# A change to a kernel

A Trainium2 kernel in Tile. Each change is traced through the code before it is run; then its result is given, and at the end why.

## The inputs

From the reference program:

~~~python
D_MODEL = 1024
BATCH = 1
SEQ = 512
DEPTH = 1
GRID_W = 64
CTX_LEN = 256
N_MIXERS = 2
N_A_LAYERS = (DEPTH + N_MIXERS - 1) // N_MIXERS
N_B_LAYERS = DEPTH // N_MIXERS
POOL_WINDOWS = (2, 4, 8, 16)
POOL_GROUPS = 4
POOL_GROUP_DIM = D_MODEL // POOL_GROUPS
NA_HEADS = 16
NA_HEAD_DIM = D_MODEL // NA_HEADS
WIN_H = 8
WIN_W = 16
COL_BAND = 2 * WIN_W
D_FF = 2816
CONV_W = 3
ADA_CHUNKS = 6
EPS = 1e-6
NEG_INF = -1e30
DEPTH_2 = 2
CHUNK = 64
Q_BLOCK = 128
N_HEADS = 16
HEAD_DIM = 64
D_ATT = N_HEADS * HEAD_DIM
SSM_GROUP = 16
D_SSM = D_MODEL
N_GROUPS = D_SSM // SSM_GROUP
STATE = 64
_FF_RAW = -(-8 * D_MODEL // 3)
D_FF_2 = -(-_FF_RAW // 256) * 256
N_FOX = (DEPTH_2 + 1) // 2
N_S5 = DEPTH_2 // 2
DT_MIN = 1e-3
DT_MAX = 1e-1
_drawn_inputs = setup_inputs
def setup_inputs(seed=0):
    out = dict(first_inputs(seed))
    for name, value in second_inputs(seed + 1).items():
        if name != "x":
            out[name + "_2"] = value
    return out
def setup_inputs(seed=0):
    import zlib
    import numpy as np
    out = dict(_drawn_inputs(seed))
    spreads = {}
    factors = {'ffn_conv_b': 3.846,
     'fox_q_gain_2': 4.061,
     'fox_k_gain_2': 4.102,
     's5_lam_re_2': 200.0,
     'mix_post_gain_2': 2.757,
     'ffn_post_gain_2': 3.717,
     's5_log_dt_2': 37.28,
     's5_lam_im_2': 34.456,
     's5_b_re_2': 48.048,
     's5_b_im_2': 48.224,
     's5_c_re_2': 48.864,
     's5_c_im_2': 48.12}
    for name, (base, spread) in spreads.items():
        noise = np.random.default_rng([zlib.crc32(name.encode()), seed]).standard_normal(out[name].shape)
        drawn = base * np.exp(spread * noise) if base else spread * noise
        out[name] = jnp.asarray(drawn.astype(out[name].dtype))
    for name, factor in factors.items():
        out[name] = (out[name] * factor).astype(out[name].dtype)
    return out
~~~

## The kernel

This version passes the check below. Parts that the changes do not touch are left out, as marked.

~~~python
from contextlib import ExitStack
import numpy as np
import concourse.bass as bass
import concourse.tile as tile
from concourse import mybir
from concourse._compat import with_exitstack
F32 = mybir.dt.float32
F32R = mybir.dt.float32r
I32 = mybir.dt.int32
AF = mybir.ActivationFunctionType
ALU = mybir.AluOpType
PSUM = bass.MemoryType.PSUM
S = 512
D = 1024
KD = 8
# ... lines 16 to 18 left out
NW = 8
RAW = 3
NSLOT = 51
HALF = 256
# ... lines 23 to 31 left out
class Weights:
    def __init__(self, k, units):
        self.k, self.units = k, units
        self.nd = self.np = self.ng = self.freed = 0
        self.raw, self.ready = [], []
        self.limit = len(units)
    def dma(self):
        while self.nd < min(len(self.units), self.limit) and self.nd - self.np < RAW:
            ap = self.units[self.nd]
            t = self.k.wp.tile([128, 1024], F32, name="raw", tag="raw", bufs=RAW)
            t = t[:, :ap.shape[1]]
            self.k.nc.sync.dma_start(t, ap)
            self.raw.append(t)
            self.nd += 1
    def prep(self):
# ... lines 47 to 50 left out
        hi = self.k.wp.tile([128, 1024], F32R, name="whi", tag="whi", bufs=NW)[:, :n]
        lo = self.k.wp.tile([128, 1024], F32R, name="wlo", tag="wlo", bufs=NW)[:, :n]
        nc.scalar.activation(hi, t, AF.Copy)
        nc.vector.tensor_tensor(lo, t, hi.bitcast(F32), op=ALU.subtract)
# ... lines 55 to 57 left out
    def fill(self):
        while self.np < min(len(self.units), self.limit, self.freed + NW):
            self.prep()
# ... lines 61 to 68 left out
class Kern:
    def __init__(self, ctx, tc, a):
        self.tc, self.nc, self.a, self.ctx = tc, tc.nc, a, ctx
        nc = self.nc
        self.cp = ctx.enter_context(tc.tile_pool(name="cp", bufs=1))
        self.wp = ctx.enter_context(tc.tile_pool(name="wp", bufs=1))
        self.xp = ctx.enter_context(tc.tile_pool(name="xp", bufs=1))
        self.pp = ctx.enter_context(tc.tile_pool(name="pp", bufs=8, space=PSUM))
        self.sp = None
        self.dram = ctx.enter_context(tc.tile_pool(name="dr", bufs=1, space=bass.MemoryType.DRAM))
        self.bg = []
    def ps(self, name="ps"):
        return self.pp.tile([128, 512], F32, name=name, tag="ps", bufs=8)
    def s(self, name="s", dt=F32):
        return self.sp.tile([128, 512], dt, name=name, tag="s")
    def small(self, shape, name, dt=F32, bufs=2):
        return self.cp.tile(shape, dt, name=name, tag=name, bufs=bufs)
    def col(self, name, i):
        if name == "g2p":
            return self.g2p[:, i:i + 1]
        o, w = _COLS[name]
        assert i < w
        return self.cols[:, o + i:o + i + 1]
    def cslice(self, name):
        o, w = _COLS[name]
        return self.cols[:, o:o + w]
# ... lines 95 to 99 left out
    def split(self, src, hi, lo):
        self.nc.scalar.activation(hi, src, AF.Copy)
        self.nc.vector.tensor_tensor(lo, src, hi.bitcast(F32), op=ALU.subtract)
    def consts(self):
# ... lines 104 to 108 left out
        self.ones = self.cp.tile([128, 2], F32, name="ones")
# ... lines 110 to 116 left out
    def sums(self, ps, ssq, tts):
        for t in tts:
            self.nc.tensor.matmul(ps[:, t:t + 1], ssq[:, t * 128:(t + 1) * 128], self.ones[:, 0:1],
                                  start=True, stop=True)
    def rsqrt(self, src, n, out, mean, eps):
# ... lines 122 to 126 left out
        ts, tt, stt = nc.vector.tensor_scalar, nc.vector.tensor_tensor, nc.vector.scalar_tensor_tensor
# ... lines 128 to 148 left out
    def boundary(self, fin, post, pre, nxt):
# ... lines 150 to 153 left out
        ssq = self.s("ssq")
        H = (slice(0, HALF), slice(HALF, S))
        def evac(m, h, ps):
            c = slice(0, S) if h is None else H[h]
            pc = slice(0, S) if h is None else slice(0, HALF)
# ... lines 159 to 171 left out
        last = list(range(KD - sk, KD))
# ... lines 173 to 177 left out
        sps = self.ps("sums")
        bps = self.ps("bc")
# ... lines 180 to 200 left out
        ssq2 = self.s("ssq2")
        if nxt is not None:
            nxt.begin()
            uh = [self.s("uh", F32R) for _ in range(KD)]
            ul = [self.s("ul", F32R) for _ in range(KD)]
# ... lines 206 to 269 left out
        self.sums(sp2, ssq2, (0, 1, 2, 3))
        rs = self.small([128, 4], "rs")
# ... lines 272 to 274 left out
    def rs_bc(self, rs):
# ... lines 276 to 278 left out
        self.nc.scalar.activation(t, p, AF.Copy)
        return t
class FFN:
# ... lines 282 to 285 left out
    def begin(self):
        k = self.k
        self.gu = [k.w.get() for _ in range(4)]
        self.gp = [k.ps("grp") for _ in range(4)]
    def group(self, kk, h):
        c = slice(0, S) if h is None else (slice(0, HALF), slice(HALF, S))[h]
        uh, ul = self.u
        for (wh, wl), p in zip(self.gu, self.gp):
            w = slice(kk * 128, (kk + 1) * 128)
            self.k.mm3(p[:, c], wh[:, w], wl[:, w], uh[kk][:, c], ul[kk][:, c], kk == 0, kk == KD - 1)
    def up(self, wu, p):
        uh, ul = self.u
        for kk in range(KD):
            w = slice(kk * 128, (kk + 1) * 128)
            self.k.mm3(p, wu[0][:, w], wu[1][:, w], uh[kk], ul[kk], kk == 0, kk == KD - 1)
    def evac(self, m, pg, pv, quick):
        k, nc = self.k, self.k.nc
        h = k.s("h")
        if self.conv:
            acc = []
            for j, p in ((0, pg), (22, pv)):
                t = k.s("cv")
                nc.scalar.activation(t, p, AF.Identity, bias=k.col("conv_b", j + m),
                                     scale=k.col("conv_w", 44 + j + m))
                nc.vector.scalar_tensor_tensor(t[:, 1:S], p[:, 0:S - 1], k.col("conv_w", j + m), t[:, 1:S],
                                               op0=ALU.mult, op1=ALU.add)
                nc.vector.scalar_tensor_tensor(t[:, 0:S - 1], p[:, 1:S], k.col("conv_w", 88 + j + m),
                                               t[:, 0:S - 1], op0=ALU.mult, op1=ALU.add)
                acc.append(t)
            g = k.s("gl")
            nc.scalar.activation(g, acc[0], AF.Gelu_apprx_tanh)
            v = acc[1]
        else:
# ... lines 319 to 321 left out
            nc.scalar.activation(g, t, AF.Silu)
# ... lines 323 to 326 left out
        k.split(h, hh, hl)
        self.h.append((hh, hl))
    def dthunk(self, w, p, j, c, n):
        def f():
            hh, hl = self.h[j]
            ws = slice(j * 128, (j + 1) * 128)
            self.k.mm3(p, w[0][:, ws], w[1][:, ws], hh[:, c], hl[:, c], j == 0, j == n - 1)
        return f
    def run(self):
# ... lines 336 to 338 left out
        for part, n in enumerate(PARTS):
# ... lines 340 to 346 left out
            for i, m in enumerate(ms):
# ... lines 348 to 352 left out
                pend.append((m, pg, pv))
# ... lines 354 to 360 left out
            y = [k.s("yp") for _ in range(KD)] if part == 0 else self.y
            def yev(mm, p):
                if part == 0:
                    nc.scalar.activation(y[mm], p, AF.Copy)
# ... lines 365 to 368 left out
            p0, p1 = k.ps("py"), k.ps("py")
            c = slice(0, S)
# ... lines 371 to 376 left out
            for mm in range(2, KD):
                w = k.w.get()
                p = k.ps("py")
                for j in range(n):
                    self.dthunk(w, p, j, c, n)()
                yev(mm, p)
            self.y = y
        self.skew = 4
        self.fw = {}
    def thunks(self, m, h, p):
        k = self.k
        if m not in self.fw:
            self.fw[m] = k.w.get()
        n = PARTS[-1]
        c = slice(0, S) if h is None else (slice(0, HALF), slice(HALF, S))[h]
        pc = slice(0, S) if h is None else slice(0, HALF)
        return [self.dthunk(self.fw[m], p[:, pc], j, c, n) for j in range(n)]
    def retire(self, m):
        if m < KD - self.skew:
            self.k.w.retire(1)
        elif m == KD - 1:
            self.k.w.retire(self.skew)
    def fin(self):
        return Fin(self)
class Fin:
    def __init__(self, f):
        self.f, self.skew, self.y = f, f.skew, f.y
    def psum(self, m):
        return self.f.k.ps()
    def thunks(self, m, h, p):
        return self.f.thunks(m, h, p)
    def retire(self, m):
        self.f.retire(m)
    def evac(self, y, c, ps, pc):
        self.f.k.nc.vector.tensor_tensor(y[:, c], y[:, c], ps[:, pc], op=ALU.add)
# ... lines 412 to 656 stand in the diff
        self.skew, self.y = 4, None
        self.w, self.p, self.done = {}, {}, {}
    def psum(self, m):
        if m not in self.p:
            self.p[m] = self.k.ps("po")
        return self.p[m]
    def mv(self, t, h):
        if not self.perm:
            return t if h is None else t[:, h * HALF:(h + 1) * HALF]
        if h is None:
            return t
        return t.rearrange("p (t j) -> p t j", t=8)[:, :, h * 32:(h + 1) * 32]
    def thunks(self, m, h, p, n=KD):
        if m not in self.w:
            self.w[m] = self.k.w.get()
        wh, wl = self.w[m]
        out = p if h is None else p[:, 0:HALF]
        def f(kk):
            ws = slice(kk * 128, (kk + 1) * 128)
            zh, zl = self.z[kk]
            self.k.mm3(out, wh[:, ws], wl[:, ws], self.mv(zh, h), self.mv(zl, h), kk == 0, kk == KD - 1)
        n0 = self.done.get(m, 0) if h is None else 0
        r = [lambda kk=kk: f(kk) for kk in range(n0, n)]
        if h is None:
            self.done[m] = n
        return r
    def retire(self, m):
        if m < KD - self.skew:
            self.k.w.retire(1)
        elif m == KD - 1:
            self.k.w.retire(self.skew)
    def evac(self, y, c, ps, pc):
        if self.perm:
            nj = (pc.stop - pc.start) // 8
            o = y[:, c].rearrange("p (j t) -> p j t", t=8)
            i = ps[:, pc].rearrange("p (t j) -> p j t", j=nj)
            self.k.nc.scalar.activation(o, i, AF.Copy)
        else:
            self.k.nc.scalar.activation(y[:, c], ps[:, pc], AF.Copy)
class Fox:
# ... lines 697 to 699 left out
    def begin(self):
        k = self.k
        self.gu = [k.w.get() for _ in range(4)]
        self.gp = [k.ps("grp") for _ in range(4)]
    def group(self, kk, h):
        uh, ul = self.u
        mm = self.k.nc.tensor.matmul
        for t in ((0, 1), (2, 3))[h] if h is not None else range(4):
            tc = slice(t * 128, (t + 1) * 128)
            for c in range(2):
                wh, wl = self.gu[2 * c + kk // 4]
                ws = slice((kk % 4) * 256, (kk % 4 + 1) * 256)
                out = self.gp[t][:, c * 256:(c + 1) * 256]
                first, last = kk == 0, kk == KD - 1
                mm(out, uh[kk][:, tc], wh[:, ws], start=first and c == 0, stop=False, skip_group_check=True)
                mm(out, uh[kk][:, tc], wl[:, ws], start=False, stop=False, skip_group_check=True)
                mm(out, ul[kk][:, tc], wh[:, ws], start=False, stop=last, skip_group_check=True)
# ... lines 717 to 722 left out
    def tok(self, us, t, out, n=256):
        uh, ul = self.u
        tc = slice(t * 128, (t + 1) * 128)
        for kk in range(KD):
            rh, rl = self.wslice(us, kk, n)
            self.k.mm3(out, uh[kk][:, tc], ul[kk][:, tc], rh, rl, kk == 0, kk == KD - 1)
    def chunk(self, nu, ev, n=256):
        st = {}
        def f(t):
            k = self.k
            if t == 0:
                st["u"] = [k.w.get() for _ in range(nu)]
            if n > 256:
                p = k.ps("pc")
                self.tok(st["u"], t, p[:, 0:n], n)
                ev(t, p)
            else:
                if t % 2 == 0:
                    st["p"] = k.ps("pc")
# ... lines 742 to 749 left out
    def qk_ev(self, pr):
        k, nc = self.k, self.k.nc
        def ev(t, p):
            if t == 0:
                self.qr[pr] = [k.s("qr") for _ in range(2)]
            o = self.qr[pr][t // 2][:, (t % 2) * 256:(t % 2 + 1) * 256]
            nc.scalar.activation(o, p, AF.Copy, scale=self.rs[:, t:t + 1])
# ... lines 757 to 759 left out
    def qk_norm(self, pr):
        k, nc = self.k, self.k.nc
        ss = k.small([128, 16], "qss", bufs=2)
        r = k.small([128, 16], "qrn", bufs=2)
# ... lines 764 to 771 left out
        for i in range(2):
            v = qr[i].rearrange("p (a d) -> p a d", d=64)
            nc.vector.tensor_tensor(v, v, r[:, 8 * i:8 * i + 8, None].to_broadcast([128, 8, 64]), op=ALU.mult)
    def qk_tr(self, pr):
        k, nc = self.k, self.k.nc
        qr = self.qr.pop(pr)
        out = []
        for j in range(2):
# ... lines 780 to 783 left out
            hi, lo = k.s("qkh", F32R), k.s("qkl", F32R)
            g = (self.qg8 if j == 0 else k.col("kg", 0))
            nc.scalar.activation(hi, p, AF.Copy, scale=g)
            nc.vector.scalar_tensor_tensor(lo, p, g, hi.bitcast(F32), op0=ALU.mult, op1=ALU.subtract)
            out += [hi, lo]
        self.qkT[pr] = out
    def v_ev(self, qd):
        k, nc = self.k, self.k.nc
        def ev(t, p):
            if t == 0:
                self.v[qd] = [k.s("v") for _ in range(2)]
            o = self.v[qd][t // 2][:, (t % 2) * 256:(t % 2 + 1) * 256]
            nc.scalar.activation(o, p[:, 0:256], AF.Copy, scale=self.rs[:, t:t + 1])
# ... lines 797 to 810 left out
        nc.scalar.activation(e, e, AF.Exp, scale=-1.0)
        nc.scalar.activation(l, e, AF.Ln, bias=k.ones[0:16, 0:1])
        nc.vector.tensor_tensor(z, z, l, op=ALU.subtract)
        on = k.s("fo")[0:16, :]
        nc.gpsimd.memset(on, 1.0)
        c = k.s("fc")[0:16, :]
        nc.vector.tensor_tensor_scan(c, on, z, 0.0, op0=ALU.mult, op1=ALU.add)
        nc.scalar.activation(e, c, AF.Copy, scale=-1.0)
# ... lines 819 to 825 left out
    SEG = ((0, 0, 128), (0, 128, 384), (1, 0, 384), (2, 0, 512))
# ... lines 827 to 840 left out
        self.bias[h] = b3
    def sc(self, h):
# ... lines 843 to 859 left out
        bias = self.bias.pop(h)
        for b in range(4):
# ... lines 862 to 864 left out
            nc.vector.tensor_tensor_reduce(out=s3[i][:, c0:c1], in0=p3[i][:, o:o + n], in1=bias[i][:, c0:c1],
                                           op0=ALU.add, op1=ALU.max, scale=1.0, scalar=-3.0e38,
                                           accum_out=mx[:, b:b + 1])
            nc.vector.tensor_scalar(nm[:, b:b + 1], mx[:, b:b + 1], -1.0, None, op0=ALU.mult)
            nc.scalar.activation(s3[i][:, c0:c1], s3[i][:, c0:c1], AF.Exp, bias=nm[:, b:b + 1],
                                 accum_out=rsum[:, b:b + 1])
# ... lines 871 to 876 left out
    def tr(self, h):
        k, nc = self.k, self.k.nc
        s3 = self.p.pop(h)
        ps = [k.ps("ptr") for _ in range(3)]
        pt = [k.s("pT") for _ in range(3)]
        for j in range(4):
            i, o = ((0, 0), (1, 0), (2, 0), (1, 384))[j]
            for b in range(j, 4):
                si, c0, _ = self.SEG[b]
# ... lines 886 to 929 left out
    def og_tr(self, g):
        k, nc = self.k, self.k.nc
        og = self.og.pop(g)
        for f in range(2):
# ... lines 934 to 937 left out
            hi, lo = k.s("ogh", F32R), k.s("ogl", F32R)
# ... lines 939 to 942 left out
        self.qr, self.qkT, self.v, self.ck, self.bias = {}, {}, {}, {}, {}
# ... lines 944 to 1014 left out
class S5Prep:
# ... lines 1016 to 1022 left out
        self.first = [self.init0, self.init1, self.init2]
        self.todo = [lambda i=i: self.piece(i) for i in range(18)]
        self.st, self.bc = {}, {}
# ... lines 1026 to 1079 left out
        nc.scalar.activation(sn, sn, AF.Sin, scale=-1.0, bias=self.hpi)
# ... lines 1081 to 1087 left out
    def init2(self):
        k, nc = self.k, self.k.nc
        tt = nc.vector.tensor_tensor
# ... lines 1091 to 1095 left out
        tt(t[1], lre, lre, op=ALU.mult)
        tt(t[2], lim, lim, op=ALU.mult)
        tt(t[1], t[1], t[2], op=ALU.add)
        nc.vector.reciprocal(t[1], t[1])
        tt(t[2], nre, lre, op=ALU.mult)
        tt(t[3], aim, lim, op=ALU.mult)
        tt(t[2], t[2], t[3], op=ALU.add)
        tt(self.zr, t[2], t[1], op=ALU.mult)
        tt(t[2], aim, lre, op=ALU.mult)
        tt(t[3], nre, lim, op=ALU.mult)
        tt(t[2], t[2], t[3], op=ALU.subtract)
        tt(self.zi, t[2], t[1], op=ALU.mult)
    def elem(self, i):
# ... lines 1109 to 1115 left out
        ar, ai = wc[:, 0:256], wc[:, 256:512]
        bc = self.bc.pop(i)
# ... lines 1118 to 1141 left out
        g(q(ar), bb(br), n8(0), op=ALU.mult)
        g(q(t4), bb(bi), n8(1), op=ALU.mult)
        g(ar, ar, t4, op=ALU.subtract)
# ... lines 1145 to 1155 left out
    def mats(self, i):
# ... lines 1157 to 1162 left out
        for h in range(2):
            hr = slice(64 * h, 64 * h + 64)
            for ri, c in ((0, cr), (1, ci)):
                src = c[hr].rearrange("p (r x) -> p r x", r=2)[:, :, 16:144]
# ... lines 1167 to 1175 left out
        ks = k.s("s5ks")[0:16, :].rearrange("p (r h x) -> p r h x", r=2, h=2)
# ... lines 1177 to 1184 left out
        ks = ks.rearrange("p r h x -> p (r h) x")
# ... lines 1186 to 1191 left out
class S5:
# ... lines 1193 to 1232 left out
    def sv(self, m):
# ... lines 1234 to 1247 left out
        tt, gt = nc.vector.tensor_tensor, nc.gpsimd.tensor_tensor
        ar, ai, br, bi = a[:, 0:256], a[:, 256:512], b[:, 0:256], b[:, 256:512]
        tt(ar, vr, c, op=ALU.mult)
        tt(br, vi, s, op=ALU.mult)
        tt(ai, vi, c, op=ALU.mult)
        tt(bi, vr, s, op=ALU.mult)
        tt(ar, ar, br, op=ALU.add)
        tt(ai, ai, bi, op=ALU.subtract)
        nc.vector.tensor_tensor_scan(br, d0, ar, 0.0, op0=ALU.mult, op1=ALU.add)
# ... lines 1257 to 1263 left out
        gt(ar, br, c, op=ALU.mult)
        gt(ai, br, s, op=ALU.mult)
        tt(w1, bi, s, op=ALU.mult)
        tt(w2, bi, c, op=ALU.mult)
# ... lines 1268 to 1294 left out
    def gelu(self, m):
# ... lines 1296 to 1298 left out
        hi, lo = k.s("yh", F32R), k.s("yl", F32R)
# ... lines 1300 to 1303 left out
        for kk in ks:
# ... lines 1305 to 1307 left out
    def glu_ev(self, m, p):
# ... lines 1309 to 1312 left out
        nc.scalar.activation(t, p, AF.Tanh, scale=0.5)
        nc.vector.scalar_tensor_tensor(t, t, 1.0, y, op0=ALU.add, op1=ALU.mult)
        hi, lo = k.s("zh", F32R), k.s("zl", F32R)
        nc.scalar.activation(hi, t, AF.Copy, scale=0.5)
        nc.vector.scalar_tensor_tensor(lo, t, 0.5, hi.bitcast(F32), op0=ALU.mult, op1=ALU.subtract)
# ... lines 1318 to 1380 left out
def _step(self):
    if self.bg:
        self.bg.pop(0)()
Kern.step = _step
def ffn_units(up, down):
    u = []
    m = 0
    for p, n in enumerate(PARTS):
        for _ in range(n):
            u += [up[m, 0], up[m, 1]]
            m += 1
        for yy in range(KD):
            u.append(down[p][yy])
    return u
def prestart(k, nxt, pre):
    nc = k.nc
    nxt.begin()
    uh = [k.s("uh", F32R) for _ in range(KD)]
    ul = [k.s("ul", F32R) for _ in range(KD)]
    nxt.u = (uh, ul)
    ssq = k.s("ssq2")
    for i in range(KD):
        g = k.col(*pre(i))
        nc.scalar.activation(uh[i], k.x[i], AF.Copy, scale=g)
        nc.vector.scalar_tensor_tensor(ul[i], k.x[i], g, uh[i].bitcast(F32), op0=ALU.mult, op1=ALU.subtract)
        if i == 0:
            nc.scalar.activation(ssq, k.x[i], AF.Square)
        else:
            q = k.s("sq")
            nc.scalar.activation(q, k.x[i], AF.Square)
            nc.gpsimd.tensor_tensor(ssq, ssq, q, op=ALU.add)
        nxt.group(i, None)
    sp2 = k.ps("sums2")
    k.sums(sp2, ssq, (0, 1, 2, 3))
    nxt.rs = k.small([128, 4], "rs")
# ... lines 1416 to 1418 left out
def body(ctx, tc, a, phases):
    k = Kern(ctx, tc, a)
    units = []
    for ph in phases:
        if ph == "p1":
            units += [a["pool"][i] for i in range(2)]
            units += ffn_units(a["f1_up"], [a["f1_d%d" % p] for p in range(len(PARTS))])
        if ph == "m0":
            units += list_units(a["fox_qk"], 8, 2)[:4] + [a["fox_v0"][:, :816], a["fox_v0"][:, 816:1632],
                                                           a["fox_v0"][:, 1632:]]
            for kind, i in (("q", 2), ("q", 3), ("v", 1), ("q", 4), ("q", 5), ("g", 0), ("v", 2), ("q", 6),
# ... lines 1430 to 1432 left out
                units += [t[i][:, 0:1024], t[i][:, 1024:2048]]
            units += [a["fox_out"][m] for m in range(8)]
        if ph == "m1":
            for nm in ("s5_win", "s5_glu", "s5_wout"):
                units += [a[nm][m] for m in range(8)]
        if ph in ("w0", "w1"):
            i = int(ph[1])
            units += ffn_units(a["sw_up"][i], [a["sw_d%d" % p][i] for p in range(len(PARTS))])
    k.w = Weights(k, units)
    with tc.manual_schedule():
        k.consts()
        k.load_x()
        k.sp = ctx.enter_context(tc.tile_pool(name="sp", bufs=NSLOT))
        if "m1" in phases:
            k.prep = S5Prep(k)
            if "w0" not in phases:
                for f in k.prep.first + k.prep.todo:
                    f()
            elif "p1" not in phases:
                k.bg += k.prep.first
        objs = [make(k, ph) for ph in phases]
        if phases[0] == "p1":
            Start(k).run(objs[0])
            if "m1" in phases:
                k.bg += k.prep.first
        else:
            k.w.fill()
            prestart(k, objs[0], objs[0].pre)
        for o, nx, ph in zip(objs, objs[1:] + [None], phases):
            if ph == "w0" and "m1" in phases:
                k.bg += k.prep.todo
            o.run()
            while k.bg:
                k.step()
            k.boundary(o.fin(), o.post, nx and nx.pre, nx)
def list_units(t, n, parts):
    r = []
    for i in range(n):
        w = t[i].shape[1] // parts
        r += [t[i][:, j * w:(j + 1) * w] for j in range(parts)]
    return r
def make(k, ph):
    i = int(ph[1])
    if ph == "p1":
        o = FFN(k, True)
        o.post = lambda j: ("g2p", j)
# ... lines 1479 to 1485 left out
def cols_array(ins):
    v = np.zeros((128, NCOLS), np.float32)
    def put(name, arr, off=0):
        o, w = _COLS[name]
        arr = np.asarray(arr).reshape(-1, 128).T
        v[:, o + off:o + off + arr.shape[1]] = arr
    put("c", ins["c"])
    put("ada_b", ins["ada_b"])
    for n, s in (("mix_pre", "mix_pre_g"), ("mix_post", "mix_post_g"), ("ffn_pre", "ffn_pre_g"),
                 ("ffn_post", "ffn_post_g"), ("pool_scale", "pool_scale"), ("conv_w", "ffn_conv_w"),
                 ("conv_b", "ffn_conv_b"), ("pre2", "mix_pre_gain_2"), ("post2", "mix_post_gain_2"),
                 ("fpre2", "ffn_pre_gain_2"), ("fpost2", "ffn_post_gain_2")):
        put(n, ins[s])
    put("qg", np.concatenate([np.asarray(ins["fox_q_gain_2"]).ravel()] * 2))
    put("kg", np.concatenate([np.asarray(ins["fox_k_gain_2"]).ravel()] * 2))
    return v
def up_units(g, u):
    r = [np.asarray(w).reshape(8, 128, 22, 128).transpose(2, 1, 0, 3).reshape(22, 128, 1024) for w in (g, u)]
    return np.ascontiguousarray(np.stack(r, 1))
def down_units(w):
    out = []
    h0 = 0
    for n in PARTS:
        b = np.asarray(w)[h0 * 128:(h0 + n) * 128].reshape(n, 128, 8, 128).transpose(2, 1, 0, 3)
        out.append(np.ascontiguousarray(b.reshape(8, 128, n * 128)))
        h0 += n
    return out
def ssm_order():
    return np.arange(128).reshape(8, 16).T.ravel()
def tok_units(w):
    w = np.asarray(w)
    return w.reshape(8, 128, w.shape[1]).transpose(1, 0, 2).reshape(128, -1)
def sq_units(w):
# ... lines 1519 to 1525 stand in the diff
    e = np.zeros((4, 16), np.float32)
# ... lines 1527 to 1533 stand in the diff
        f["f1_d%d" % p] = d
    w = np.asarray(ins["fox_w_in_2"])[0]
    f["fox_qk"] = np.stack([tok_units(np.concatenate([w[:, i * 128:(i + 1) * 128],
                                                      w[:, 1024 + i * 128:1024 + (i + 1) * 128]], 1)) for i in range(8)])
    f["fox_v0"] = tok_units(np.concatenate([w[:, 2048:2304], w[:, 4096:4112]], 1))
    f["fox_v"] = np.stack([tok_units(w[:, 2048 + i * 256:2048 + (i + 1) * 256]) for i in range(1, 4)])
    f["fox_g"] = np.stack([tok_units(w[:, 3072 + i * 256:3072 + (i + 1) * 256]) for i in range(4)])
    f["fox_out"] = sq_units(np.asarray(ins["fox_w_out_2"])[0])
    i8 = lambda n: np.asarray(ins[n])[0]
    cpt = lambda v: v.reshape(32, 2, 64).transpose(1, 2, 0).reshape(128, 32)
    f["s5_par"] = np.ascontiguousarray(np.concatenate(
        [cpt(i8("s5_lam_re_2")), cpt(i8("s5_lam_im_2")),
         cpt(np.broadcast_to(i8("s5_log_dt_2")[:, None], (64, 64)))], 1))
    b4 = [i8(n).reshape(32, 2, 64, 16).transpose(1, 2, 0, 3).reshape(128, 32, 16) for n in ("s5_b_re_2", "s5_b_im_2")]
    c4 = [i8(n).transpose(0, 2, 1).reshape(32, 2, 64, 16).transpose(1, 2, 0, 3).reshape(128, 32, 16)
          for n in ("s5_c_re_2", "s5_c_im_2")]
    f["s5_bc"] = np.ascontiguousarray(np.stack(b4 + c4, 1).reshape(128, 4, 16, 32).transpose(2, 0, 1, 3).reshape(16, 128, 128))
    f["s5_d"] = np.ascontiguousarray(i8("s5_d_2").reshape(64, 16).T)
    row = np.concatenate([np.arange(1, 65), np.arange(9), [0.0], np.ones(63)]).astype(np.float32)
    f["s5_cst"] = np.ascontiguousarray(np.broadcast_to(row, (128, 137)))
    for n, w in (("s5_win", "s5_w_in_2"), ("s5_glu", "s5_w_glu_2"), ("s5_wout", "s5_w_out_2")):
        o = (np.arange(8)[:, None] * 128 + ssm_order()[None]).ravel()
        m = i8(w)
        if n != "s5_wout":
            m = m[:, o]
        if n != "s5_win":
            m = m[o]
        f[n] = sq_units(m)
    f["bf"] = np.ascontiguousarray(np.asarray(ins["fox_b_f_2"]).reshape(16, 1))
    f["x"] = np.ascontiguousarray(np.asarray(ins["x"])[0].T.reshape(8, 128, 512).transpose(1, 0, 2))
    f["cols"] = cols_array(ins)
    f["ident"] = np.eye(128, dtype=np.float32)
    f["sw_up"] = np.stack([up_units(ins["ffn_w_gate_2"][i], ins["ffn_w_up_2"][i]) for i in range(2)])
    d = [down_units(ins["ffn_w_down_2"][i]) for i in range(2)]
# ... lines 1568 to 1570 left out
def kernel(**inputs):
# ... lines 1572 to 1584 left out
    return np.ascontiguousarray(y.transpose(1, 0, 2).reshape(1024, 512).T)[None]
~~~

## The check

Each version is built for the chip and then run in the instruction-level simulator with its race detector on. The run must end, and the outputs must be finite and agree with the reference within bounds. A version can fail by a data race, a semaphore race, a deadlock, NaN or inf, wrong values, a read of memory that it has not written, or a refusal by the build. The simulator fills memory that was never written with NaN and refuses most reads of bytes that still belong to an earlier tile. Tile gives a tile its slot at its first write; tiles of one tag take their slots in the order in which the code first writes them, while other ready work may be reordered; a deadlock over slots is found when the kernel is built.

## Change 1, to the kernel above

~~~diff
--- before.py
+++ after.py
@@ -412,245 +412,281 @@
 class Start:
     def __init__(self, k):
         self.k = k
-    def more(self, n):
+    def issue(self, n):
         k = self.k
-        for j, kk in self.queue[:n]:
-            t = [k.s("ada") for _ in range(2)]
-            for i in range(2):
-                k.nc.sync.dma_start(t[i], k.a["ada"][j, kk][:, i * 512:(i + 1) * 512])
-            self.pc[j, kk] = t
+        for j, i, pe in self.queue[:n]:
+            if pe:
+                t = k.wp.tile([128, 1024], F32, name="adap", tag="raw", bufs=RAW)
+            else:
+                t = k.wp.tile([128, 1024], F32, name="adad", tag="wlo", bufs=NW)
+            k.nc.sync.dma_start(t, k.a["ada_p" if pe else "ada_d"][j, i])
+            self.pc[j, i, pe] = t
         self.queue = self.queue[n:]
-    def ada_dve(self, j, kk, first):
+    def dots(self, t, col):
+        for i in range(2):
+            self.k.nc.vector.tensor_tensor_reduce(out=t[i], in0=t[i], in1=self.csb[i], op0=ALU.mult, op1=ALU.add,
+                                                  scale=1.0, scalar=0.0, accum_out=self.dc[:, i, col:col + 1])
+    def dve(self, j, i):
+        t = self.pc.pop((j, i, False))
+        self.dots([t[:, 0:512], t[:, 512:1024]], j * 8 + 4 + i)
+    def pe(self, j, i):
+        k, nc = self.k, self.k.nc
+        if i == 0:
+            self.row[j] = k.ps("ar")
+        t = self.pc.pop((j, i, True))
+        for h in range(2):
+            kk = 2 * i + h
+            nc.tensor.matmul(self.row[j][0:1, :], self.cs[:, kk:kk + 1], t[:, h * 512:(h + 1) * 512],
+                             start=kk == 0, stop=kk == 7)
+        if i == 3:
+            r = k.s("arow")
+            nc.scalar.activation(r[0:1, :], self.row.pop(j)[0:1, :], AF.Copy)
+            self.arow[j] = r
+    def pcols(self, j):
+        k, nc = self.k, self.k.nc
+        p = k.ps("ac")
+        r = self.arow.pop(j)
+        for i in range(4):
+            nc.tensor.matmul(p[:, i:i + 1], r[0:1, i * 128:(i + 1) * 128], k.ones[0:1, 0:1], start=True, stop=True)
+        c = slice(j * 8, j * 8 + 4)
+        nc.vector.tensor_tensor(self.mods[:, c], p[:, 0:4], k.cslice("ada_b")[:, c], op=ALU.add)
+    def dcols(self, j, n):
         nc = self.k.nc
-        t = self.pc[j, kk]
-        if first:
-            self.acc[j] = [self.k.s("acc") for _ in range(2)]
-        for a, w in zip(self.acc[j], t):
-            if first:
-                nc.vector.tensor_scalar(a, w, self.cs[:, kk:kk + 1], None, op0=ALU.mult)
-            else:
-                nc.vector.scalar_tensor_tensor(a, w, self.cs[:, kk:kk + 1], a, op0=ALU.mult, op1=ALU.add)
-        self.more(1)
-    def ada_pe(self, j, ks):
-        k, nc = self.k, self.k.nc
-        p = [k.ps("ar") for _ in range(2)]
-        for kk in ks:
-            for i in range(2):
-                nc.tensor.matmul(p[i][0:1, :], self.cs[:, kk:kk + 1], self.pc[j, kk][i],
-                                 start=kk == ks[0], stop=kk == ks[-1])
-            self.more(1)
-        r = [k.s("arow") for _ in range(2)]
-        for i in range(2):
-            nc.scalar.activation(r[i][0:1, :], p[i][0:1, :], AF.Copy)
-        self.row[j] = r
-    def ada_cols(self, j, last=None):
-        k, nc = self.k, self.k.nc
-        p = k.ps("ac")
-        srcs = []
-        if j in self.acc:
-            srcs.append((self.acc.pop(j), 128, self.k.ones[:, 0:1]))
-        if j in self.row:
-            srcs.append((self.row.pop(j), 1, self.k.ones[0:1, 0:1]))
-        if last is not None:
-            srcs.append((self.pc[j, last], 128, self.cs[:, last:last + 1]))
-        for n, (t, kr, o) in enumerate(srcs):
-            for i in range(8):
-                nc.tensor.matmul(p[:, i:i + 1], t[i // 4][0:kr, i % 4 * 128:(i % 4 + 1) * 128], o, start=(n == 0 and i == 0),
-                                 stop=n == len(srcs) - 1, skip_group_check=True)
-        nc.vector.tensor_tensor(self.mods[:, j * 8:(j + 1) * 8], p[:, 0:8], k.cslice("ada_b")[:, j * 8:(j + 1) * 8],
-                                op=ALU.add)
+        c = slice(j * 8 + 8 - n, j * 8 + 8)
+        nc.vector.tensor_tensor(self.mods[:, c], self.dc[:, 0, c], self.dc[:, 1, c], op=ALU.add)
+        nc.vector.tensor_tensor(self.mods[:, c], self.mods[:, c], self.k.cslice("ada_b")[:, c], op=ALU.add)
     def mod(self, j):
         return self.mods[:, j * 8:(j + 1) * 8]
-    def sumsq(self, tiles, adds):
-        k, nc = self.k, self.k.nc
-        ssq = k.s("ssq")
-        nc.scalar.activation(ssq, tiles[0], AF.Square)
-        for t in tiles[1:]:
-            q = k.s("sq")
-            nc.scalar.activation(q, t, AF.Square)
-            adds(ssq, ssq, q, op=ALU.add)
-        return ssq
-    def norm(self, ssq):
-        k = self.k
+    def norm(self, parts):
+        k, nc = self.k, self.k.nc
         sp = k.ps("sums")
-        k.sums(sp, ssq, range(4))
+        for t in range(4):
+            for i, q in enumerate(parts):
+                nc.tensor.matmul(sp[:, t:t + 1], q[:, t * 128:(t + 1) * 128], k.ones[:, 0:1],
+                                 start=i == 0, stop=i == len(parts) - 1)
         r = k.small([128, 4], "rs")
         for g in k.rsqrt(sp[:, 0:4], 4, r, 1.0 / D, EPS):
             g()
         p = k.ps("bc")
         k.bcast(p, r, range(4))
         return p
-    def mix(self, i):
+    def square(self, i, src):
+        k, nc = self.k, self.k.nc
+        q = k.s("sq")
+        nc.scalar.activation(q, src, AF.Square)
+        if i in (0, 1, 7):
+            self.sq.append(q)
+        elif i % 2 == 0:
+            nc.gpsimd.tensor_tensor(self.sq[0], self.sq[0], q, op=ALU.add)
+        else:
+            nc.vector.tensor_tensor(self.sq[1], self.sq[1], q, op=ALU.add)
+    def window(self, i, eng):
         k, nc = self.k, self.k.nc
         g = i // 2
         w = 2 << g
-        tt = nc.gpsimd.tensor_tensor if i in (4, 6) else nc.vector.tensor_tensor
-        u = self.u[i]
-        sc = k.wp.tile([128, 1024], F32, name="win", tag="whi", bufs=NW)
-        a = sc[:, 0:512 + 16]
-        b = k.wp.tile([128, 1024], F32, name="win2", tag="whi", bufs=NW)[:, 0:528] if w > 2 else None
-        lo, hi = 1, 527
-        if w > 2:
+        tt = eng.tensor_tensor
+        u = self.xr[i]
+        out = k.s("win")
+        e = w // 2
+        ec = self.edge[:, 16 * g:16 * g + 16]
+        if w == 2:
+            tt(out[:, 1:512], u[:, 0:511], u[:, 1:512], op=ALU.add)
+            tt(out[:, 0:1], u[:, 0:1], ec[:, 0:1], op=ALU.mult)
+        else:
+            a = k.wp.tile([128, 1024], F32, name="win", tag="whi", bufs=NW)[:, 0:528]
+            b = k.wp.tile([128, 1024], F32, name="win2", tag="whi", bufs=NW)[:, 0:528] if w > 4 else None
+            lo, hi = 1, 527
             nc.gpsimd.memset(a[:, 0:8], 0.0)
             nc.gpsimd.memset(a[:, 521:528], 0.0)
-        tt(a[:, 9:520], u[:, 0:511], u[:, 1:512], op=ALU.add)
-        nc.gpsimd.tensor_copy(a[:, 8:9], u[:, 0:1])
-        if w > 2:
+            nc.gpsimd.tensor_copy(a[:, 8:9], u[:, 0:1])
             nc.gpsimd.tensor_copy(a[:, 520:521], u[:, 511:512])
-        d = 1
-        while 2 * d < w:
-            lo, hi = lo + d, hi - d
-            tt(b[:, lo:hi], a[:, lo - d:hi - d], a[:, lo + d:hi + d], op=ALU.add)
-            a, b = b, a
-            d *= 2
-        e = w // 2
-        ec = self.edge[:, 16 * g:16 * g + 16]
-        nc.vector.tensor_tensor(a[:, 8:8 + e], a[:, 8:8 + e], ec[:, 0:e], op=ALU.mult)
-        nc.vector.tensor_tensor(a[:, 520 - e:520], a[:, 520 - e:520], ec[:, 16 - e:16], op=ALU.mult)
-        z = k.s("z")
-        nc.vector.scalar_tensor_tensor(z, a[:, 8:520], 1.0 / w, u, op0=ALU.mult, op1=ALU.subtract)
-        hi_, lo_ = k.s("zh", F32R), k.s("zl", F32R)
-        k.split(z, hi_, lo_)
-        self.z[i] = (hi_, lo_)
+            tt(a[:, 9:520], u[:, 0:511], u[:, 1:512], op=ALU.add)
+            d = 1
+            while 4 * d < w:
+                lo, hi = lo + d, hi - d
+                tt(b[:, lo:hi], a[:, lo - d:hi - d], a[:, lo + d:hi + d], op=ALU.add)
+                a, b = b, a
+                d *= 2
+            tt(out, a[:, 8 - d:520 - d], a[:, 8 + d:520 + d], op=ALU.add)
+            tt(out[:, 0:e], out[:, 0:e], ec[:, 0:e], op=ALU.mult)
+            tt(out[:, 512 - e:512], out[:, 512 - e:512], ec[:, 16 - e:16], op=ALU.mult)
+        self.win[i] = out
     def run(self, nxt):
         k, nc = self.k, self.k.nc
-        self.pc, self.acc, self.row, self.z = {}, {}, {}, {}
+        self.pc, self.row, self.arow, self.win = {}, {}, {}, {}
         self.mods = k.cp.tile([128, 48], F32, name="mods")
+        self.dc = k.cp.tile([128, 2, 48], F32, name="dc")
         self.cs = k.cp.tile([128, 8], F32, name="cs")
-        self.edge = k.cp.tile([128, 64], F32, name="edge")
+        self.edge = k.cp.tile([128, 72], F32, name="edge")
+        self.csb = [k.s("csb") for _ in range(2)]
+        for i in range(2):
+            nc.sync.dma_start(self.csb[i], k.a["c_row"][0:1, i * 512:(i + 1) * 512].to_broadcast([128, 512]))
         nc.sync.dma_start(self.edge, k.a["edge"])
+        order = (1, 0, 2, 4, 3)
+        self.queue = [(j, i, pe) for j in order for i in range(4) for pe in (True, False)]
+        x = k.x
+        self.issue(6)
         nc.scalar.activation(self.cs, k.cslice("c"), AF.Silu)
-        order = (1, 0, 2, 4, 3)
-        self.queue = [(j, kk) for j in order for kk in range(8)]
-        self.more(7)
+        self.sq = []
+        for i in range(KD):
+            self.square(i, x[i])
+            if i == 5:
+                for h in range(2):
+                    nc.scalar.activation(self.csb[h], self.csb[h], AF.Silu)
+        def pe(j, i):
+            self.pe(j, i)
+            self.issue(2)
+        pe(1, 0)
+        bc = self.norm(self.sq)
+        bcs = k.s("bcs")
+        nc.scalar.activation(bcs, bc, AF.Copy)
+        pe(1, 1)
+        xr = self.xr = [k.s("xr") for i in range(KD)]
+        for i in (6, 4):
+            nc.gpsimd.tensor_tensor(xr[i], x[i], bcs, op=ALU.mult)
+            self.window(i, nc.gpsimd)
+        for i in (0, 1):
+            nc.vector.tensor_tensor(xr[i], x[i], bc, op=ALU.mult)
+            self.dve(1, i)
+        for i in (0, 1):
+            self.window(i, nc.vector)
+        pe(1, 2)
+        pe(1, 3)
+        for i in (2, 3, 5, 7):
+            nc.vector.tensor_tensor(xr[i], x[i], bc, op=ALU.mult)
+        self.dve(1, 2)
+        self.dve(1, 3)
+        pe(0, 0)
+        self.pcols(1)
+        self.dcols(1, 4)
+        for i in (2, 3):
+            self.window(i, nc.vector)
+        self.pe(0, 1)
+        k.w.limit = 1
+        k.w.dma()
+        self.dve(0, 0)
+        self.window(5, nc.vector)
+        self.pe(0, 2)
         k.w.limit = 2
         k.w.dma()
-        x = k.x
-        ssq = self.sumsq(x, nc.vector.tensor_tensor)
-        bc = self.norm(ssq)
-        xr = []
-        for i in range(KD):
-            t = k.s("xr")
-            nc.vector.tensor_tensor(t, x[i], bc, op=ALU.mult)
-            xr.append(t)
-        self.u = xr
-        for j in order[:2]:
-            for kk in range(5):
-                self.ada_dve(j, kk, kk == 0)
-            self.ada_pe(j, (5, 6, 7))
-            self.ada_cols(j)
+        self.dve(0, 1)
+        self.window(7, nc.vector)
+        self.dve(0, 2)
+        pe(0, 3)
         gm = k.small([128, 8], "gm", bufs=1)
+        ngm = k.small([128, 8], "ngm", bufs=1)
+        nsh = k.small([128, 8], "nsh", bufs=1)
         nc.vector.scalar_tensor_tensor(gm, self.mod(1), 1.0, k.cslice("mix_pre"), op0=ALU.add, op1=ALU.mult)
-        for i in (6, 4, 0, 1, 2, 3, 5, 7):
-            nc.scalar.activation(xr[i], xr[i], AF.Identity, scale=gm[:, i:i + 1],
-                                 bias=self.mods[:, i:i + 1])
+        nc.vector.tensor_scalar(ngm, gm, -1.0, None, op0=ALU.mult)
+        nc.vector.tensor_tensor(gm, gm, self.edge[:, 64:72], op=ALU.mult)
+        self.dve(0, 3)
+        self.pcols(0)
+        self.dcols(0, 4)
+        sh = self.mod(0)
+        nc.vector.tensor_scalar(nsh, sh, -1.0, None, op0=ALU.mult)
         k.w.fill()
         wu = [k.w.get(), k.w.get()]
+        self.issue(4)
+        pe(2, 0)
+        pe(2, 1)
         y = [None] * KD
-        ssq = k.s("ssq")
-        firsty = [True]
+        z = [None] * KD
+        self.sq = []
         def pool_mm(g):
             wh, wl = wu[g // 2]
             for mt in range(2):
                 p = k.ps("pp")
                 for kt in range(2):
                     o = (g % 2) * 512 + kt * 256 + mt * 128
-                    zh, zl = self.z[2 * g + kt]
+                    zh, zl = z[2 * g + kt]
                     k.mm3(p, wh[:, o:o + 128], wl[:, o:o + 128], zh, zl, kt == 0, kt == 1)
                 i = 2 * g + mt
                 y[i] = k.s("y")
-                nc.scalar.activation(y[i], p, AF.Copy, scale=k.col("pool_scale", i))
-                if firsty[0]:
-                    nc.scalar.activation(ssq, y[i], AF.Square)
-                    firsty[0] = False
+                if mt:
+                    nc.vector.tensor_scalar(y[i], p, k.col("pool_scale", i), None, op0=ALU.mult)
                 else:
-                    q = k.s("sq")
-                    nc.scalar.activation(q, y[i], AF.Square)
-                    nc.gpsimd.tensor_tensor(ssq, ssq, q, op=ALU.add)
-        self.mix(6)
-        self.mix(4)
-        self.mix(0)
-        self.mix(1)
-        pool_mm(0)
-        self.ada_pe(2, range(8))
-        self.mix(2)
-        self.mix(3)
-        pool_mm(1)
-        self.mix(5)
-        pool_mm(2)
-        self.mix(7)
-        pool_mm(3)
+                    nc.scalar.activation(y[i], p, AF.Copy, scale=k.col("pool_scale", i))
+                self.square(i, y[i])
+        def z1(i):
+            nc.scalar.activation(self.win[i], self.win[i], AF.Identity, scale=gm[:, i:i + 1], bias=sh[:, i:i + 1])
+            nc.vector.scalar_tensor_tensor(xr[i], xr[i], ngm[:, i:i + 1], self.win[i], op0=ALU.mult, op1=ALU.add)
+        def z2(i):
+            b = nsh[:, i:i + 1]
+            h, l = k.s("zh", F32R), k.s("zl", F32R)
+            nc.scalar.activation(h, xr[i], AF.Identity, bias=b)
+            nc.vector.scalar_tensor_tensor(l, xr[i], b, h.bitcast(F32), op0=ALU.add, op1=ALU.subtract)
+            z[i] = h, l
+        for i in range(KD + 1):
+            if i < KD:
+                z1(i)
+            if i:
+                z2(i - 1)
+            if i and i % 2 == 0:
+                pool_mm(i // 2 - 1)
+            if i in (2, 4):
+                pe(2, 2 + (i - 2) // 2)
+            if i == 6:
+                self.dve(2, 0)
+                self.dve(2, 1)
         k.w.retire(2)
-        self.ada_cols(2)
-        for kk in range(5):
-            self.ada_dve(4, kk, kk == 0)
-        bc = self.norm(ssq)
+        self.dve(2, 2)
+        self.dve(2, 3)
+        self.pcols(2)
+        self.dcols(2, 4)
         gp = k.small([128, 8], "gp", bufs=1)
         nc.vector.tensor_tensor(gp, self.mod(2), k.cslice("mix_post"), op=ALU.mult)
-        ssq2 = k.s("ssq2")
+        bc = self.norm(self.sq)
+        for i in range(4):
+            pe(4, i)
+        self.pcols(4)
+        for i in range(4):
+            self.dve(4, i)
+        self.dcols(4, 4)
+        gm2 = k.small([128, 8], "gm2", bufs=1)
+        nc.vector.scalar_tensor_tensor(gm2, self.mod(4), 1.0, k.cslice("ffn_pre"), op0=ALU.add, op1=ALU.mult)
+        self.sq = []
         for i in range(KD):
             t = k.s("xt")
             nc.vector.scalar_tensor_tensor(t, y[i], gp[:, i:i + 1], bc, op0=ALU.mult, op1=ALU.mult)
-            nc.vector.tensor_tensor(x[i], x[i], t, op=ALU.add)
-            if i == 0:
-                nc.scalar.activation(ssq2, x[i], AF.Square)
-            else:
-                q = k.s("sq")
-                nc.scalar.activation(q, x[i], AF.Square)
-                nc.gpsimd.tensor_tensor(ssq2, ssq2, q, op=ALU.add)
-        self.ada_pe(4, (5, 6, 7))
-        self.ada_cols(4)
-        bc = self.norm(ssq2)
-        xr = []
-        for i in range(KD):
-            t = k.s("xr")
-            nc.vector.tensor_tensor(t, x[i], bc, op=ALU.mult)
-            xr.append(t)
-        gm2 = k.small([128, 8], "gm2", bufs=1)
-        nc.vector.scalar_tensor_tensor(gm2, self.mod(4), 1.0, k.cslice("ffn_pre"), op0=ALU.add, op1=ALU.mult)
-        for kk in range(4):
-            self.ada_dve(3, kk, kk == 0)
-        self.ada_pe(3, (4, 5, 6))
+            (nc.gpsimd if i % 2 else nc.vector).tensor_tensor(x[i], x[i], t, op=ALU.add)
+            self.square(i, x[i])
+        for i in range(4):
+            pe(3, i)
         k.w.limit = len(k.w.units)
         k.w.fill()
-        self.ada_cols(3, 7)
+        for i in range(4):
+            self.dve(3, i)
+        bc = self.norm(self.sq)
+        self.pcols(3)
+        self.dcols(3, 4)
+        sh2 = self.mod(3)
         nxt.begin()
         uh = [k.s("uh", F32R) for _ in range(KD)]
         ul = [k.s("ul", F32R) for _ in range(KD)]
         nxt.u = (uh, ul)
+        def u1(i):
+            nc.vector.scalar_tensor_tensor(xr[i], x[i], gm2[:, i:i + 1], bc, op0=ALU.mult, op1=ALU.mult)
+        u1(0)
         for i in range(KD):
-            u = xr[i]
-            nc.scalar.activation(u, xr[i], AF.Identity, scale=gm2[:, i:i + 1], bias=self.mod(3)[:, i:i + 1])
-            k.split(u, uh[i], ul[i])
+            b = sh2[:, i:i + 1]
+            nc.scalar.activation(uh[i], xr[i], AF.Identity, bias=b)
+            if i + 1 < KD:
+                u1(i + 1)
+            nc.vector.scalar_tensor_tensor(ul[i], xr[i], b, uh[i].bitcast(F32), op0=ALU.add, op1=ALU.subtract)
             nxt.group(i, None)
-        self.a5 = None
-        k.bg += [lambda kk=kk: self.late(kk) for kk in range(10)]
+        k.bg += [lambda kk=kk: self.late(kk) for kk in range(9)]
         k.g2p = k.cp.tile([128, 8], F32, name="g2p")
     def late(self, n):
         k, nc = self.k, self.k.nc
-        if n == 0:
-            self.a5 = [k.s("acc5") for _ in range(2)]
-        if n == 9:
-            return self.late_cols()
         if n:
-            kk = n - 1
-            for t, a in zip(self.pc.pop((5, kk)), self.a5):
-                if kk == 0:
-                    nc.vector.tensor_scalar(a, t, self.cs[:, kk:kk + 1], None, op0=ALU.mult)
-                else:
-                    nc.vector.scalar_tensor_tensor(a, t, self.cs[:, kk:kk + 1], a, op0=ALU.mult, op1=ALU.add)
+            self.dots(self.pc.pop(n - 1), 40 + n - 1)
         if n < 8:
-            self.pc[5, n] = [k.s("ada5") for _ in range(2)]
+            self.pc[n] = [k.s("ada5") for _ in range(2)]
             for i in range(2):
-                nc.sync.dma_start(self.pc[5, n][i], k.a["ada"][5, n][:, i * 512:(i + 1) * 512])
-    def late_cols(self):
-        k, nc = self.k, self.k.nc
-        p = k.ps("ac")
-        for i in range(8):
-            nc.tensor.matmul(p[:, i:i + 1], self.a5[i // 4][:, (i % 4) * 128:(i % 4 + 1) * 128], k.ones[:, 0:1],
-                             start=True, stop=True)
-        nc.vector.tensor_tensor(self.mod(5), p[:, 0:8], k.cslice("ada_b")[:, 40:48], op=ALU.add)
-        nc.vector.tensor_tensor(k.g2p, self.mod(5), k.cslice("ffn_post"), op=ALU.mult)
+                nc.sync.dma_start(self.pc[n][i], k.a["ada_l"][n][:, i * 512:(i + 1) * 512])
+        if n == 8:
+            self.dcols(5, 8)
+            nc.vector.tensor_tensor(k.g2p, self.mod(5), k.cslice("ffn_post"), op=ALU.mult)
 class OutProj:
     def __init__(self, k, z, perm):
         self.k, self.z, self.perm = k, z, perm
@@ -1519,7 +1555,12 @@
     return np.ascontiguousarray(np.asarray(w).reshape(8, 128, 8, 128).transpose(2, 1, 0, 3).reshape(8, 128, 1024))
 def host_arrays(ins):
     f = {}
-    f["ada"] = np.ascontiguousarray(np.asarray(ins["ada_w"])[0].reshape(8, 128, 6, 1024).transpose(2, 0, 1, 3))
+    w = np.asarray(ins["ada_w"])[0].reshape(1024, 6, 1024)[:, :5]
+    f["ada_p"] = np.ascontiguousarray(w[:, :, :512].reshape(4, 2, 128, 5, 512).transpose(3, 0, 2, 1, 4)
+                                      .reshape(5, 4, 128, 1024))
+    f["ada_d"] = np.ascontiguousarray(w[:, :, 512:].transpose(1, 2, 0).reshape(5, 4, 128, 1024))
+    f["ada_l"] = np.ascontiguousarray(np.asarray(ins["ada_w"])[0][:, 5120:].T.reshape(8, 128, 1024))
+    f["c_row"] = np.ascontiguousarray(np.asarray(ins["c"]).reshape(1, 1024))
     f["pool"] = np.ascontiguousarray(np.asarray(ins["pool_w"])[0].reshape(2, 2, 2, 128, 256)
                                      .transpose(0, 3, 1, 2, 4).reshape(2, 128, 1024))
     t = np.arange(S)
@@ -1527,7 +1568,8 @@
     for g, w in enumerate((2, 4, 8, 16)):
         r = w / (np.minimum(t + w // 2, S) - np.maximum(t - w // 2, 0)).astype(np.float32)
         e[g, :8], e[g, 8:] = r[:8], r[-8:]
-    f["edge"] = np.ascontiguousarray(np.broadcast_to(e.reshape(1, 64), (128, 64)))
+    e = np.concatenate([e.ravel(), np.repeat(1.0 / np.array([2, 4, 8, 16], np.float32), 2)]).reshape(1, 72)
+    f["edge"] = np.ascontiguousarray(np.broadcast_to(e, (128, 72)))
     w = np.asarray(ins["ffn_w_up"])[0]
     f["f1_up"] = up_units(w[:, :FF], w[:, FF:])
     for p, d in enumerate(down_units(np.asarray(ins["ffn_w_down"])[0])):
~~~

### Trace

1. The diff, in order.
- `Start.issue` replaces `more`. It loads `adap` tiles into tag `raw` (3 slots) and `adad` tiles into tag `wlo` (8 slots); formerly these sat in tag `s`.
- `dots`, `dve`, `dcols` form dot products on the Vector engine into `dc` [128,2,48]. `pe`, `pcols` form the other half through PSUM rows.
- `norm` sums three square parts; `square` splits the adds over two engines.
- `window` uses `whi` scratch and an `s` output, before the modulation.
- `run` is reordered. `edge` grows to 72 columns, and `csb`, `ngm`, `nsh` are new.
- `late` uses `dots`. Host arrays `ada_p`, `ada_d`, `ada_l`, `c_row` are new.

2. Host layouts. `ada_p` has [j, i, p, h, 512] with input row (2i+h)*128+p, and `pe` takes `kk = 2 * i + h` with columns h*512: they match. `ada_d` is [j, i, p, k] for output 512+i*128+p. `dve(j,i)` writes column j*8+4+i, and `dcols(j,4)` adds j*8+4 to j*8+7. `ada_l` gives block n-1 to column 40+n-1, and `dcols(5,8)` covers 40 to 47. These indices close.

3. Does modulation after the window keep the values? The old z is mean(u)-u with u = gm*xr+sh. The new `z1` makes win*gm/w+sh, then adds -gm*xr. `ngm` is taken before gm is multiplied by `edge[:, 64:72]`. `z2` adds -sh, so the same z results.

4. Window bounds. For w=4, d stays 1 and out = a[7:519]+a[9:521], with a[0:8] and a[521:528] zeroed, and a[8], a[520] copied. For w=8, b covers [2,526) and the last add reads [6,518) and [10,522). For w=16 the last range is [4,524), and the reads are [4,516) and [12,524). For w=2, out[0] = u[0]*2, and the right edge factor is 1. No unwritten byte is read.

5. PSUM. In `norm`, each column finishes its three matmuls before the next column starts. The Trainium skill, on PSUM, says a `first_mm` clears bits in the whole bank and not data; finished columns therefore survive. `pcols` has single-matmul columns. Each `row[j]` has its own bank from kk=0 to kk=7. The Pool engine reads `bcs`, an SBUF copy, never `bc`. Vector operations take one PSUM tensor at most.

6. Unwritten reads: `arow` is read in row 0 only, which the copy wrote. `dc` columns are read only after their dots. `sq` gets entries at i = 0, 1, 7, and additions at 2 to 6 find index 0 or 1 present. `csb` is activated at i=5, before the first `dve`.

7. Is every `pc` entry issued before use? There are 40 entries. The initial 6 plus 17 pairs equals 40: four calls for j=1, `pe(0,0)`, `pe(0,3)`, two pairs in `issue(4)`, four for j=2, four for j=4, and `pe(3,0)`. `self.pe(0,1)` was issued in `pe(1,2)`, and `self.pe(0,2)` in `pe(1,3)`. `pe(0,3)` was issued in `pe(0,0)`. All are present.

8. Tag `raw`, 3 slots. The order is p10, p11, p12, p13, p00, p01, p02, p03, W0, W1, p20, and so on. W0 comes after `self.pe(0,1)` and W1 after `self.pe(0,2)`. p20 comes inside `pe(0,3)`, after the read. p21 and p22 follow `k.w.fill()`, which prepares W0 and W1. Later ones follow one read each. The tag never needs a fourth slot.

9. Tag `wlo`, 8 slots, first part. d10 to d13 and d00 to d03 fill all eight. d20 comes after `dve(1,*)` and `dve(0,0..2)`, so slots are free. W0lo and W1lo follow `dve(0,3)`. After `issue(4)` the live set is d20, d21, d22, W0lo, W1lo. `pe(2,0)` adds d23, and `pe(2,1)` adds d40, making 7. At i=2, `pe(2,2)` adds d41, making 8.

10. Does d42 at i=4 need a ninth slot? `pool_mm(1)` stands earlier in the same trip, and `wu[g // 2]` has then used W0 for the last time. Seven are live and d42 takes the eighth. The four `dve(2,*)` follow, at i=6 and after the loop.

11. Group 4 and group 3. At `pe(4,0)` the j=2 tiles and W1lo are finished, so d40 to d43 are live. d30, d31 and d32 make 7. `dve(4,0..3)` then frees four, and `pe(3,0)` adds d33. Live now: d30, d31, d32, d33.

12. Next comes `k.w.limit = len(k.w.units)` and `k.w.fill()`, before `for i in range(4): self.dve(3, i)`. `fill` runs while `self.np < min(len, limit, self.freed + NW)`. np is 2, and `retire(2)` should make freed 2 (its body is left out), so the bound is 10 and eight units are prepared. Each writes a new `wlo` tile with `nc.vector.tensor_tensor(lo, t, hi.bitcast(F32), ...)`.

13. Is there room? Four slots are free. Units 2, 3, 4, 5 take them. Unit 6 needs a slot held by d30 to d33. No weight of this batch is released, since `nxt.begin()` stands later. The only releases are `dve(3,0..3)`, which run on the same Vector queue and stand behind all eight subtractions. The demand is 12 tiles for 8 slots.

14. Can a reorder save it? `dve(3,0)` writes in place and into `dc`, is no first write of a new tag tile, and depends only on its DMA and `csb`. A scheduler free to lift ready Vector work above the blocked subtraction would pass. The body is under `with tc.manual_schedule():`, whose name points to code order being kept. In that order the Vector queue waits at unit 6's lo for a release that only its own later instruction gives. Every other ring use in steps 8 to 11 fits code order exactly; this one alone does not.

15. Remaining places. `whi`: ten window scratch tiles on 8 slots, each with its reads closed before reuse. At the fill all are dead, so eight hi tiles fit. Tag `s`: xr 8, win 8, y 8, csb 2 and a few temporaries stay well under 51. Later, uh and ul (16), xr, csb and small ones also fit. `csb` held through `late` takes the two slots of the former `acc5`.

16. Weighing: arithmetic, indices, PSUM groups and operands close. The one place that does not is the `fill` before `dve(3, i)` in tag `wlo`. The forecast is a slot deadlock found at build; the doubt is whether the scheduler lifts the ready dot products over the blocked write.

Verdict before the run: it deadlocks (chance of passing: 40 in 100).

### Result

The version deadlocked.

~~~text
DeadlockException: Deadlock detected!
Tile wlo_746 (needed by I-748, InstTensorTensor from kernel.py::54) is waiting for a slot of tag 'wlo' (without tag= or offset=, a tile's tag is its name) of pool 'wp' (bufs=8); all of that tag's slots are held by adad_621, adad_627, adad_635, adad_705, wlo_722, wlo_728, wlo_734, wlo_740.
Tile raw_749 (needed by I-750, InstDMACopy from kernel.py::43) is waiting for a slot of tag 'raw' (without tag= or offset=, a tile's tag is its name) of pool 'wp' (bufs=3); all of that tag's slots are held by raw_731, raw_737, raw_743.
If the tiles on a line above must be live at the same time, raise bufs= for their tag or give some of them another tag.
  line 1623, in kernel: with tile.TileContext(nc) as tc:
~~~

## Trying a fix

Steps 12 and 13 found it: `wlo_746`, written by I-748, is unit 6's lo, while `adad_621`, `adad_627`, `adad_635`, `adad_705` are d30 to d33 and `wlo_722` to `wlo_740` units 2 to 5. The `dve(3, i)` calls must precede `fill`; `raw_749` waits only in consequence.

~~~diff
--- before.py
+++ after.py
@@ -653,8 +653,8 @@
         for i in range(4):
             pe(3, i)
+        for i in range(4):
+            self.dve(3, i)
         k.w.limit = len(k.w.units)
         k.w.fill()
-        for i in range(4):
-            self.dve(3, i)
         bc = self.norm(self.sq)
         self.pcols(3)
~~~

All twenty `adad` tiles are then read before the batch. Both pool weights are also done, so the eight new lo tiles find eight free slots in `wlo`. The dot products need only `csb` and DMAs issued by `pe(3, 0)`, so they wait on no weight. No tile is added and `whi` and `raw` keep their write order. What remains is a later fault that the build had not reached, in left-out lines or in the values, which looks less likely than a pass. Chance of passing: 84 in 100.

The patched version passed the check.

The pass confirms that with `dve(3, i)` first the build orders `wlo`; the patched version was not run on a chip. It cures the fault and keeps all of change 1, but gives up preparing weights ahead of these dots. The cause's "must precede `fill`" is too strong: a limit of 6 there, raised after the dots, also fits four free slots. The forecast's "eight new lo tiles" leans on the left-out `retire`.

## Why change 1 failed

The deciding rule is that `wlo` has eight slots and a tile written in code order cannot take one whose release comes later on the engine that it blocks. It comes from the code and the message; the demand of twelve also rests on the left-out body of `retire`. Before the change the pieces were `k.s("ada")` tiles in tag `s`, so the same early fill met an empty `wlo`.

On a chip. The build stops while the instructions are being ordered, so no program exists and nothing reaches a chip.

The trace in hindsight. The forecast was right, for the real cause. Steps 11 to 13 decided it, and they hold. The message shows the eight holders and the stop, not the count of eight preparations, for which step 12 rested on the left-out body of `retire`. Step 14 took the fixed order from the name `manual_schedule`; the result settles that doubt, since the dots were not lifted over the blocked write. Step 13 did not mention the `raw` tag, stuck as well, likely as a consequence. The patched version passed, so the check found no second fault behind the first.

To carry over. When staged data is moved into a tag that a prefetch loop also fills, count at each fill the staged tiles and the loop's earlier tiles that are still to be read, plus the tiles the loop will write. If the sum exceeds `bufs`, check that no read that must free a slot stands behind the write that waits for that slot, on the same engine or through other waits. Moving the reads up and capping the loop until they are done both meet this.
